# PSUM bank assignment and semaphore waits in the dilated-attention PV step and the memory cross-attention pipeline

A Trainium2 kernel in raw Bass, reviewed for correctness before it was run.

## The reference

~~~python
import jax, jax.numpy as jnp
from jax import lax
import numpy as np
D_MODEL = 1024
BATCH = 1
SEQ = 1024
DEPTH = 1
N_MEM = 256
GDN_HEADS = 4
GDN_HEAD_DIM = 128
GDN_CONV = 4
GDN_CHUNK = 64
SWA_HEADS = 8
SWA_HEAD_DIM = 64
DILATED_BRANCHES = ((128, 1), (512, 4), (2048, 16))
SWA_BLOCK = 128
MEM_HEADS = 4
MEM_HEAD_DIM = D_MODEL // MEM_HEADS
D_FF = 2816
EPS = 1e-6
GDN_W = GDN_HEADS * GDN_HEAD_DIM
SWA_W = SWA_HEADS * SWA_HEAD_DIM
MIX_W = GDN_W + SWA_W
IN_SIZES = (GDN_W, GDN_W, GDN_W, GDN_W, GDN_HEADS, GDN_HEADS, SWA_W, SWA_W, SWA_W)
IN_COLS = sum(IN_SIZES)
IN_SPLITS = tuple(int(c) for c in np.cumsum(IN_SIZES)[:-1])
kernel_name = "hybrid_gdn_dilated_alibi_macaron_sandwich"
def rms_norm(x, g):
    xf = x.astype(jnp.float32)
    y = xf * lax.rsqrt(jnp.mean(xf * xf, axis=-1, keepdims=True) + EPS)
    return (y * g.astype(jnp.float32)).astype(x.dtype)
def swiglu(x, w_gate, w_up, w_down):
    return (jax.nn.silu(x @ w_gate) * (x @ w_up)) @ w_down
def l2_normalize(x):
    return x * lax.rsqrt(jnp.sum(x * x, axis=-1, keepdims=True) + EPS)
def causal_depthwise_conv(x, w):
    c = x.shape[-1]
    return lax.conv_general_dilated(
        x, w[:, None, :].astype(x.dtype), window_strides=(1,),
        padding=((GDN_CONV - 1, 0),), dimension_numbers=("NWC", "WIO", "NWC"),
        feature_group_count=c)
def gated_delta_chunked(q, k, v, g, beta):
    b_, h_, s_, dk = q.shape
    dv = v.shape[-1]
    c = GDN_CHUNK
    n = s_ // c
    q = q.reshape(b_, h_, n, c, dk)
    k = k.reshape(b_, h_, n, c, dk)
    v = v.reshape(b_, h_, n, c, dv)
    g = jnp.cumsum(g.reshape(b_, h_, n, c), axis=-1)
    beta = beta.reshape(b_, h_, n, c)
    idx = jnp.arange(c)
    tril = idx[:, None] >= idx[None, :]
    strict = idx[:, None] > idx[None, :]
    decay = jnp.exp(jnp.where(tril, g[..., :, None] - g[..., None, :], -jnp.inf))
    k_beta = k * beta[..., None]
    v_beta = v * beta[..., None]
    a = jnp.where(strict, jnp.einsum("bhncd,bhnsd->bhncs", k_beta, k) * decay, 0.0)
    eye = jnp.eye(c, dtype=q.dtype)
    t_mat = lax.linalg.triangular_solve(eye + a, jnp.broadcast_to(eye, a.shape),
                                        left_side=True, lower=True, unit_diagonal=True)
    u = t_mat @ v_beta
    w = t_mat @ (k_beta * jnp.exp(g)[..., None])
    qk = jnp.where(tril, jnp.einsum("bhncd,bhnsd->bhncs", q, k) * decay, 0.0)
    q_dec = q * jnp.exp(g)[..., None]
    k_dec = k * jnp.exp(g[..., -1:] - g)[..., None]
    g_last = jnp.exp(g[..., -1])
    def step(state, xs):
        u_c, w_c, qk_c, qd_c, kd_c, gl_c = xs
        v_new = u_c - w_c @ state
        o_c = qd_c @ state + qk_c @ v_new
        state = state * gl_c[..., None, None] + jnp.einsum("bhcd,bhce->bhde", kd_c, v_new)
        return state, o_c
    xs = tuple(jnp.moveaxis(t, 2, 0) for t in (u, w, qk, q_dec, k_dec, g_last))
    state0 = jnp.zeros((b_, h_, dk, dv), q.dtype)
    _, o = lax.scan(step, state0, xs)
    return jnp.moveaxis(o, 0, 2).reshape(b_, h_, s_, dv)
def gdn_mixer(q, k, v, z, a, b, conv_w, a_log, dt_bias, norm_g):
    b_, s_, _ = q.shape
    qkv = jax.nn.silu(causal_depthwise_conv(jnp.concatenate([q, k, v], axis=-1), conv_w))
    q, k, v = jnp.split(qkv.astype(jnp.float32), 3, axis=-1)
    heads = lambda t: t.reshape(b_, s_, GDN_HEADS, GDN_HEAD_DIM).transpose(0, 2, 1, 3)
    q = l2_normalize(heads(q)) * (GDN_HEAD_DIM ** -0.5)
    k = l2_normalize(heads(k))
    v = heads(v)
    beta = jax.nn.sigmoid(b.astype(jnp.float32)).transpose(0, 2, 1)
    g = -jnp.exp(a_log.astype(jnp.float32)) * jax.nn.softplus(
        a.astype(jnp.float32) + dt_bias.astype(jnp.float32))
    g = g.transpose(0, 2, 1)
    o = gated_delta_chunked(q, k, v, g, beta).transpose(0, 2, 1, 3)
    zf = z.astype(jnp.float32).reshape(b_, s_, GDN_HEADS, GDN_HEAD_DIM)
    o = o * lax.rsqrt(jnp.mean(o * o, axis=-1, keepdims=True) + EPS)
    o = o * norm_g.astype(jnp.float32) * jax.nn.silu(zf)
    return o.reshape(b_, s_, GDN_W).astype(q.dtype if False else z.dtype)
def dilated_branch(q, k, v, slopes, window, dilation):
    b_, h_, s_, dh = q.shape
    d = dilation
    n_back = window // dilation
    sub_len = s_ // d
    nb = -(-sub_len // SWA_BLOCK)
    lp = nb * SWA_BLOCK
    def gather_stride(t):
        t = t.reshape(b_, h_, sub_len, d, dh).transpose(0, 1, 3, 2, 4)
        return jnp.pad(t, ((0, 0), (0, 0), (0, 0), (0, lp - sub_len), (0, 0)))
    def kv_band(t):
        tb = t.reshape(b_, h_, d, nb, SWA_BLOCK, dh)
        prev = jnp.pad(tb, ((0, 0), (0, 0), (0, 0), (1, 0), (0, 0), (0, 0)))[:, :, :, :-1]
        return jnp.concatenate([prev, tb], axis=4)
    qb = gather_stride(q).reshape(b_, h_, d, nb, SWA_BLOCK, dh)
    kb = kv_band(gather_stride(k))
    vb = kv_band(gather_stride(v))
    s = jnp.einsum("bhrnqd,bhrnkd->bhrnqk", qb, kb) * (dh ** -0.5)
    p_idx = jnp.arange(SWA_BLOCK)
    c_idx = jnp.arange(2 * SWA_BLOCK)
    blk = jnp.arange(nb)
    delta = p_idx[:, None] + SWA_BLOCK - c_idx[None, :]
    key_pos = blk[:, None] * SWA_BLOCK + c_idx[None, :] - SWA_BLOCK
    valid = (delta >= 0)[None] & (delta <= n_back)[None] & (key_pos[:, None, :] >= 0)
    alibi = -slopes[:, None, None, None, None] * (dilation * delta).astype(jnp.float32)
    s = jnp.where(valid, s + alibi, -jnp.inf)
    m = jnp.max(s, axis=-1, keepdims=True)
    e = jnp.exp(s - m)
    l = jnp.sum(e, axis=-1, keepdims=True)
    o = jnp.einsum("bhrnqk,bhrnkd->bhrnqd", e, vb) / l
    lse = (m + jnp.log(l))[..., 0]
    o = o.reshape(b_, h_, d, lp, dh)[:, :, :, :sub_len].transpose(0, 1, 3, 2, 4).reshape(b_, h_, s_, dh)
    lse = lse.reshape(b_, h_, d, lp)[:, :, :, :sub_len].transpose(0, 1, 3, 2).reshape(b_, h_, s_)
    return o, lse
def dilated_mixer(q, k, v):
    b_, s_, _ = q.shape
    heads = lambda t: t.reshape(b_, s_, SWA_HEADS, SWA_HEAD_DIM).transpose(0, 2, 1, 3).astype(jnp.float32)
    qh, kh, vh = heads(q), heads(k), heads(v)
    slopes = 2.0 ** (-8.0 * jnp.arange(1, SWA_HEADS + 1, dtype=jnp.float32) / SWA_HEADS)
    outs, lses = [], []
    for window, dilation in DILATED_BRANCHES:
        o_i, lse_i = dilated_branch(qh, kh, vh, slopes, window, dilation)
        outs.append(o_i)
        lses.append(lse_i)
    wts = jax.nn.softmax(jnp.stack(lses, axis=0), axis=0)
    o = jnp.einsum("gbhs,gbhsd->bhsd", wts, jnp.stack(outs, axis=0))
    return o.transpose(0, 2, 1, 3).reshape(b_, s_, SWA_W).astype(q.dtype)
def memory_cross_attention(h, mem_n, wq, wk, wv, wo):
    b_, s_, _ = h.shape
    m_ = mem_n.shape[1]
    q = (h @ wq).reshape(b_, s_, MEM_HEADS, MEM_HEAD_DIM)
    k = (mem_n @ wk).reshape(b_, m_, MEM_HEADS, MEM_HEAD_DIM)
    v = (mem_n @ wv).reshape(b_, m_, MEM_HEADS, MEM_HEAD_DIM)
    s = jnp.einsum("bshd,bmhd->bhsm", q, k).astype(jnp.float32) * (MEM_HEAD_DIM ** -0.5)
    p = jax.nn.softmax(s, axis=-1).astype(v.dtype)
    o = jnp.einsum("bhsm,bmhd->bshd", p, v).reshape(b_, s_, D_MODEL)
    return o @ wo
def setup_inputs(seed: int = 0) -> dict:
    key = jax.random.key(seed)
    ks = iter(jax.random.split(key, 40))
    nrm = lambda shape, fan_in: jax.random.normal(next(ks), shape, jnp.float32) * (fan_in ** -0.5)
    gain = lambda n: 1.0 + 0.05 * jax.random.normal(next(ks), (DEPTH, n), jnp.float32)
    x = jax.random.normal(next(ks), (BATCH, SEQ, D_MODEL), jnp.float32)
    mem = jax.random.normal(next(ks), (BATCH, N_MEM, D_MODEL), jnp.float32)
    a_log = jnp.log(jax.random.uniform(next(ks), (DEPTH, GDN_HEADS), jnp.float32, 1.0, 16.0))
    dt = jnp.exp(jax.random.uniform(next(ks), (DEPTH, GDN_HEADS), jnp.float32,
                                    np.log(1e-3), np.log(1e-1)))
    dt_bias = dt + jnp.log(-jnp.expm1(-dt))
    return {
        "x": x,
        "mem": mem,
        "ffn1_pre_g": gain(D_MODEL),
        "ffn1_w_gate": nrm((DEPTH, D_MODEL, D_FF), D_MODEL),
        "ffn1_w_up": nrm((DEPTH, D_MODEL, D_FF), D_MODEL),
        "ffn1_w_down": nrm((DEPTH, D_FF, D_MODEL), D_FF),
        "ffn1_post_g": gain(D_MODEL),
        "mix_pre_g": gain(D_MODEL),
        "w_in": nrm((DEPTH, D_MODEL, IN_COLS), D_MODEL),
        "gdn_conv_w": nrm((DEPTH, GDN_CONV, 3 * GDN_W), GDN_CONV),
        "gdn_a_log": a_log,
        "gdn_dt_bias": dt_bias,
        "gdn_norm_g": gain(GDN_HEAD_DIM),
        "w_out": nrm((DEPTH, MIX_W, D_MODEL), MIX_W),
        "mix_post_g": gain(D_MODEL),
        "mem_pre_g": gain(D_MODEL),
        "mem_kv_g": gain(D_MODEL),
        "mem_wq": nrm((DEPTH, D_MODEL, D_MODEL), D_MODEL),
        "mem_wk": nrm((DEPTH, D_MODEL, D_MODEL), D_MODEL),
        "mem_wv": nrm((DEPTH, D_MODEL, D_MODEL), D_MODEL),
        "mem_wo": nrm((DEPTH, D_MODEL, D_MODEL), D_MODEL),
        "mem_post_g": gain(D_MODEL),
        "ffn2_pre_g": gain(D_MODEL),
        "ffn2_w_gate": nrm((DEPTH, D_MODEL, D_FF), D_MODEL),
        "ffn2_w_up": nrm((DEPTH, D_MODEL, D_FF), D_MODEL),
        "ffn2_w_down": nrm((DEPTH, D_FF, D_MODEL), D_FF),
        "ffn2_post_g": gain(D_MODEL),
    }
def reference(x, mem, ffn1_pre_g, ffn1_w_gate, ffn1_w_up, ffn1_w_down, ffn1_post_g,
              mix_pre_g, w_in, gdn_conv_w, gdn_a_log, gdn_dt_bias, gdn_norm_g, w_out, mix_post_g,
              mem_pre_g, mem_kv_g, mem_wq, mem_wk, mem_wv, mem_wo, mem_post_g,
              ffn2_pre_g, ffn2_w_gate, ffn2_w_up, ffn2_w_down, ffn2_post_g):
    for l in range(DEPTH):
        f = swiglu(rms_norm(x, ffn1_pre_g[l]), ffn1_w_gate[l], ffn1_w_up[l], ffn1_w_down[l])
        x = x + 0.5 * rms_norm(f, ffn1_post_g[l])
        h = rms_norm(x, mix_pre_g[l])
        proj = h @ w_in[l]
        qa, ka, va, za, aa, ba, qb, kb, vb = jnp.split(proj, IN_SPLITS, axis=-1)
        o_a = gdn_mixer(qa, ka, va, za, aa, ba, gdn_conv_w[l], gdn_a_log[l], gdn_dt_bias[l], gdn_norm_g[l])
        o_b = dilated_mixer(qb, kb, vb)
        mix = jnp.concatenate([o_a, o_b], axis=-1) @ w_out[l]
        x = x + rms_norm(mix, mix_post_g[l])
        c = memory_cross_attention(rms_norm(x, mem_pre_g[l]), rms_norm(mem, mem_kv_g[l]),
                                   mem_wq[l], mem_wk[l], mem_wv[l], mem_wo[l])
        x = x + rms_norm(c, mem_post_g[l])
        f = swiglu(rms_norm(x, ffn2_pre_g[l]), ffn2_w_gate[l], ffn2_w_up[l], ffn2_w_down[l])
        x = x + 0.5 * rms_norm(f, ffn2_post_g[l])
    return x
_drawn_inputs = setup_inputs
def setup_inputs(seed=0):
    import zlib
    import numpy as np
    out = dict(_drawn_inputs(seed))
    spreads = {}
    factors = {'ffn2_pre_g': 2.937, 'ffn2_post_g': 4.208}
    for name, (base, spread) in spreads.items():
        noise = np.random.default_rng([zlib.crc32(name.encode()), seed]).standard_normal(out[name].shape)
        drawn = base * np.exp(spread * noise) if base else spread * noise
        out[name] = __import__('jax').numpy.asarray(drawn.astype(out[name].dtype))
    for name, factor in factors.items():
        out[name] = (out[name] * factor).astype(out[name].dtype)
    return out
~~~

## The kernel before

This version failed with a data race:

~~~text
PsumBankConflict: PSUM bank conflict (core 0): DVE READ(side3) and the earlier PE WRITE(side3) both use PSUM bank 7, partitions 0-31, and nothing orders them: the earlier instruction is PE instruction #4327 and engine DVE is only synchronized with PE instructions through #4310. Two engines may not access one 2048-byte PSUM bank within the same 32-partition quadrant at the same time, reads included and whether or not their bytes overlap (here partitions 0-127 on PE and 0-127 on DVE): the bank is one single-ported RAM per partition and the hardware does not arbitrate. On trn2 the NEFF runs to completion and NRT reports TRAINIUM_NC_ERROR_TYPE_PSUM_COLLISION (NRT_EXEC_COMPLETED_WITH_ERR, code 1004), a colliding read can return corrupted data and a colliding Activation or DVE write is mostly dropped; measured for every pairing of a PE write, an Activation read or write and a DVE read or write in one block, clean across quadrants and across banks. Order the two with a semaphore wait, or put them on different banks. (neuron-cc's scheduler fences such pairs, in a pass concourse does not run; Tile serializes the accesses to each PSUM bank.)
Prior Instruction I-6702 :  PE Matmult out=[dt.float32@side3_set+256:[[512, 128], [1, 64]]] in=[dt.float32@cT_72_set+3200:[[6144, 128], [1, 64]], dt.float32@arena_74_set+5248:[[8192, 128], [1, 128]]] start_tensor_calc=False stop_tensor_calc=True tile_size=(128, 128) tile_position=(0, 0)  update:S[a_out_psum]++1
[cut]
~~~

Parts that the change does not touch are left out, as marked.

~~~python
from contextlib import ExitStack
import math
import concourse.bass as bass
from concourse import mybir
F32 = mybir.dt.float32
F32R = mybir.dt.float32r
I32 = mybir.dt.int32
ACT = mybir.ActivationFunctionType
ALU = mybir.AluOpType
AXX = mybir.AxisListType.X
P = 128
D = 1024
S = 1024
NMEM = 256
KT = D // P
TOK = 512
HALVES = S // TOK
TT = TOK // P
CH = (6, 6, 6, 4)
F0 = (0, 6, 12, 18)
EPS = 1e-6
GH, GD = 4, 128
AH, AD = 8, 64
GW = GH * GD
# ... lines 25 to 28 left out
LEVELS = (2, 4, 8, 16, 32, 64)
MH, MD = 4, 256
NEG = -1.0e30
RING = 3
NBANK = 4
HT = TOK // 2
# ... lines 35 to 38 left out
MIX_PARTS = [("c", 12, 1, "a"), ("c", 4, 1, "a"), ("c", 1, 1, "a"), ("c", 8, 1, "ad"), ("r", 4, TT, "adad")]
ROW_PARTS = [("r", 4, TT, "adad")] * 2
# ... lines 41 to 44 left out
STAGES = [("km", [("c", KT, 1, "ad")]), ("vm", [("r", 4, 2, "ad")] * 2)]
# ... lines 46 to 53 left out
START = {}
DONE = []
TILE0 = {}
BANK = []
EV = []
EVC = []
TURNS = {}
# ... lines 61 to 76 left out
                        na += e == "a"
                        nd += e == "d"
                        EV.append((e, na if e == "a" else nd))
                        EVC.append((na, nd))
                    TURNS[name] = list(range(first, first + tiles))
count_stream()
NG = len(DONE)
CUTS = {(4, 2): ((0, 1), (2, 3)), (4, 3): ((0,), (1, 2), (3,)), (2, 2): ((0,), (1,)), (2, 3): ((0,), (), (1,))}
KCUT = {2: (3, 7), 3: (2, 5, 7)}
PRE_TILES = (2, 4, 4, 4, 4, 4, 4, 4, 4)
PRE_BASE = [sum(PRE_TILES[:i]) for i in range(len(PRE_TILES))]
PRE_GAIN = (4, 0, 0, 1, 1, 2, 3, 2, 3)
POST_GAIN = ("ffn1_post_g", "ffn1_post_g", "mix_post_g", "mem_post_g", "mix_post_g", "mem_post_g",
             "ffn2_post_g", "ffn2_post_g")
POST_C = (0.5, 0.5, 1.0, 1.0, 1.0, 1.0, 0.5, 0.5)
POST_FROM = ("dn003", "dn013", "out0", "o0", "out1", "o1", "dn103", "dn113")
N_IDENT = 4
N_CONST = 8 + 3 * (1 + len(LEVELS))
N_SMALL = 10
UNITS = AH * TT
BIAS_TICKS = 8
MEMO_TICKS = 18
Q0_SUB = 3
O0_SUB = 3
def mixer_ticks(h):
    t = [("ab", k, 0) for k in range(3)]
    t += [("chunk", l, k) for l in range(TT) for k in range(20)]
    t += [("last", k, 0) for k in range(3)]
    t += [("load", k, 0) for k in range(2)]
    for u in range(-2, UNITS + 1):
        parts = [""] if h == 0 else ["a", "b"]
        if h == 0:
            t.append(("att", u, "ab"))
        else:
            if u > -2:
                t.append(("att", u, "a"))
            if u < UNITS:
                t.append(("att", u, "b"))
        if u % 8 == 0 and u > 0:
            t.append(("pair", u // 8 - 1, 0))
    t += [("conv", k, 0) for k in range(2)]
    return t
MIXER = [mixer_ticks(h) for h in range(HALVES)]
def pt_count(h, u, g):
    return u if h == 0 else UNITS + 2 * u + g
def hybrid_layer(nc, t):
    ctx = ExitStack()
    with ctx:
# ... lines 125 to 134 left out
        def sem(name):
            return ctx.enter_context(nc.semaphore(name))
        K = 1024
        sm = small("sm", [P, 28, 16])
        assert cursor[0] <= 18432
        XB = 18432
        WR = XB + 16 * K
        WH = WR + 12 * K
        WL = WH + 12 * K
        HA = WL + 12 * K
        HC = HA + 32 * K
        OT = HC + 32 * K
        CZ = OT + 16 * K
        AR = CZ + 32 * K
# ... lines 149 to 199 left out
        A = [ctx.enter_context(nc.psum_tensor(f"acc{b}", [P, 512], F32)) for b in range(NBANK)]
        SB = [ctx.enter_context(nc.psum_tensor(f"side{b}", [P, 512], F32)) for b in range(4)]
        def scratch(name, shape):
            return nc.dram_tensor(name, shape, F32, kind="Internal").ap()
# ... lines 204 to 210 left out
        RES = (oT, oT, res_hc, oT, res_cz, res_cz, oT, res_cz)
        R_OF_Q = {3: 0, 4: 1, 5: 2, 6: 3, 7: 4, 8: 5}
        HALF_OF_R = (0, 1, 0, 0, 1, 1, 0, 1)
        XN = (memx, xbuf, xbuf, oT, oT, oT, oT, res_cz, res_cz)
        OPER = (ha, hb, ha, hb, ha, hc, ha, hb, hb)
        GROW = (grow_z, grow_z, grow_a, grow_c, grow_z, grow_z, grow_z, grow_z)
        JUNK_POST = (junk_z, junk_z, junk_a, junk_c, junk_z, junk_z, junk_z, junk_z)
        JUNK_PRE = (junk_z, junk_z, junk_z, junk_z, junk_z, junk_a, junk_c, junk_z, junk_z)
        PRE_BANKS = [A if q == 6 else SB for q in range(9)]
# ... lines 220 to 296 left out
        QN, KN, KD, DECAY, A_, QK_, T_, U_, AU, R_, VNEW = 0, 1, 2, 4, 5, 6, 9, 10, 11, 14, 15
        A_S = (12, 13)
# ... lines 299 to 664 left out
        def _(pe):
# ... lines 666 to 759 left out
            def mixer(h):
# ... lines 761 to 764 left out
                def chan(b, src):
                    for hd in range(GH):
                        tr = pe.transpose(SB[b][:, hd * P:(hd + 1) * P], arena[:, src, hd * P:(hd + 1) * P], ident[:])
                    tr.then_inc(delta["kqT_psum"], 1)
                def output_tr(n, l):
                    pe.wait_ge(delta["out_normed"], n + 1)
                    for hd in range(GH):
                        tr = pe.transpose(SB[2][:, hd * P:(hd + 1) * P], chunk_of(l, 2)[:, hd, :], ident[:])
                    tr.then_inc(delta["outT_psum"], 1)
                def chunk(l, k):
                    n = h * TT + l
                    v, s = (k - 5) // 2, 2 ** ((k - 5) // 2 + 1) if k >= 5 else 0
                    if k == 0:
                        if l:
                            pe.wait_ge(delta["out_sbuf"], n)
                        else:
                            pe.wait_ge(delta["beta_decay"], h + 1)
# ... lines 782 to 784 left out
                        for hd in range(GH):
                            mm = pe.matmul(SB[3][:, hd * P:(hd + 1) * P], arena[:, QN, hd * P:(hd + 1) * P], tri_u[:],
                                           start=True, stop=True)
                        mm.then_inc(delta["tok_major"], 1)
                    elif k == 2:
                        pe.wait_ge(delta["qk_normed"], 2 * n + 2)
# ... lines 791 to 794 left out
                    elif k == 3:
# ... lines 796 to 801 left out
                        for hd in range(GH):
                            hs = slice(hd * P, (hd + 1) * P)
                            pe.matmul(SB[2][:, hs], kT[:, hd, :], kT[:, hd, :], start=True, stop=True)
                            mm = pe.matmul(SB[3][:, hs], kT[:, hd, :], qT[:, hd, :], start=True, stop=True)
                        mm.then_inc(delta["kk_qk"], 1)
                    elif k == 4:
                        pe.wait_ge(delta["T_first"], n + 1)
                        for hd in range(GH):
                            hs = slice(hd * P, (hd + 1) * P)
                            tr = pe.transpose(SB[0][:, hs], arena[:, T_, hs], ident[:])
                        tr.then_inc(delta["U_psum"], 1)
                    elif 5 <= k <= 16 and k % 2:
                        m = 6 * n + v
# ... lines 815 to 819 left out
                        for hd in range(GH):
                            hs = slice(hd * P, (hd + 1) * P)
                            mm = pe.matmul(pairs_of(SB[0][:, hs], s, 1), arena[:, A_S[v % 2], hs],
                                           pairs_of(arena[:, U_, hs], s, 1), start=True, stop=True)
                        mm.then_inc(delta["AU_psum"], 1)
                        if v:
                            for hd in range(GH):
                                hs = slice(hd * P, (hd + 1) * P)
                                tr = pe.transpose(SB[2][:, hs], arena[:, U_, hs], ident[:])
                            tr.then_inc(delta["T_psum"], 1)
                    elif 5 <= k <= 16:
                        m = 6 * n + v
# ... lines 832 to 834 left out
                        for hd in range(GH):
                            hs = slice(hd * P, (hd + 1) * P)
                            mm = pe.matmul(pairs_of(SB[1][:, hs], s, 1), arena[:, T_, hs],
                                           pairs_of(arena[:, AU, hs], s, 1), start=True, stop=True)
                        mm.then_inc(delta["UAU_psum"], 1)
                    elif k == 17:
                        pe.wait_ge(delta["U_level"], 6 * n + 6)
# ... lines 842 to 844 left out
                        for hd in range(GH):
                            hs = slice(hd * P, (hd + 1) * P)
                            pe.matmul(SB[0][:, hs], chunk_of(l, 1)[:, hd, :], state[:, hd, :], start=True, stop=True)
                            mm = pe.matmul(SB[3][:, hs], chunk_of(l, 0)[:, hd, :], state[:, hd, :], start=True, stop=True)
                        mm.then_inc(delta["kS_qS"], 1)
                    elif k == 18:
                        pe.wait_ge(delta["R_ready"], n + 1)
                        for hd in range(GH):
                            hs = slice(hd * P, (hd + 1) * P)
                            mm = pe.matmul(SB[1][:, hs], arena[:, U_, hs], arena[:, R_, hs], start=True, stop=True)
                        mm.then_inc(delta["vnew_psum"], 1)
                    elif k == 19:
                        pe.wait_ge(delta["vnew_sbuf"], n + 1)
                        pe.wait_ge(delta["decay_masked"], 4 * n + 4)
                        for hd in range(GH):
                            hs = slice(hd * P, (hd + 1) * P)
                            pe.matmul(SB[0][:, hs], arena[:, KD, hs], arena[:, VNEW, hs], start=True, stop=True)
                            mm = pe.matmul(SB[2][:, hs], arena[:, QK_, hs], arena[:, VNEW, hs], start=True, stop=True)
                        mm.then_inc(delta["out_psum"], 1)
                def qk(u):
                    hd, i = u // TT, u % TT
# ... lines 866 to 874 left out
                    if h == 0 and u >= 2:
                        pe.wait_ge(attn["max"], n - 1)
                    elif h and u >= 1:
                        pe.wait_ge(attn["max"], n)
                    for hh in range(h + 1):
                        m = min(nk - hh * TT, TT) * P
                        mm = pe.matmul(score_bank(h, n, hh)[:, 0:m], qbT[rows, p, i * P:(i + 1) * P],
                                       k_ring(p)[rows, hh, 0:m], start=True, stop=True)
                    mm.then_inc(attn["scores"], 1)
                def p_transposed(u, part):
                    n = h * UNITS + u
                    nk = h * TT + u % TT + 1
                    c0 = pt_count(h, u, part)
                    pe.wait_ge(attn["probs"], n + 1)
                    if c0:
                        pe.wait_ge(attn["pT_sbuf"], c0)
                    if u >= 9:
                        pe.wait_ge(attn["outT_sbuf"], 4 * h + (u - 1) // 8)
                    src = prob_of(n)
                    for c in range(part * TT, min(nk, (part + 1) * TT)):
                        tr = pe.transpose(SB[2][:, (c % TT) * P:(c % TT + 1) * P], src[:, c * P:(c + 1) * P], ident[:])
                    tr.then_inc(attn["pT_psum"], 1)
                def pv(u):
                    hd, i = u // TT, u % TT
                    n = h * UNITS + u
                    nk = h * TT + i + 1
                    if u >= 2:
                        pe.wait_ge(attn["out_sbuf"], n - 1)
                    pe.wait_ge(attn["pT_sbuf"], pt_count(h, u, h) + 1)
                    for c in range(nk):
                        mm = pe.matmul(SB[3][:, out_cols(n)], pt_of(n)[:, c * P:(c + 1) * P],
                                       v_ring(hd // 2)[:, c, (hd % 2) * AD:(hd % 2 + 1) * AD],
                                       start=(c == 0), stop=(c == nk - 1))
                    mm.then_inc(attn["out_psum"], 1)
                for what, l, k in MIXER[h]:
                    if what == "ab":
                        if l == 0:
                            pe.wait_ge(acc_act, EV[BANK[START[f"mix{h}"] + 16]][1])
                            for i in range(TT):
                                tr = pe.transpose(SB[0][:, i * 8:i * 8 + 8], ab_of(h)[:, i * P:(i + 1) * P], ident[0:8, 0:8])
                            tr.then_inc(delta["ab_psum"], 1)
                        elif l == 2:
                            pe.wait_ge(delta["g_ready"], h + 1)
                            pe.matmul(SB[1][:, 0:16], tri_u[:], sm[:, 0, :], start=True, stop=True)
                            pe.matmul(SB[2][:, 0:16], ones[:], sm[:, 0, :], start=True, stop=True).then_inc(delta["g_sums"], 1)
                    elif what == "chunk":
                        chunk(l, k)
                    elif what == "last" and l == 2:
                        output_tr(h * TT + TT - 1, TT - 1)
# ... lines 924 to 928 left out
                            p_transposed(u, 1)
                        if "a" in k and u >= 1:
                            pv(u - 1)
                        if "b" in k and u + 2 < UNITS:
                            if u == -2:
                                pe.wait_ge(delta["gated"], (h + 1) * TT)
                            qk(u + 2)
                    elif what == "pair":
                        pe.wait_ge(attn["out_sbuf"], h * UNITS + 8 * (l + 1))
                        pe.wait_ge(attn["pT_sbuf"], pt_count(h, min(8 * (l + 1), UNITS - 1), h) + 1)
                        for i in range(TT):
                            tr = pe.transpose(SB[2][:, i * P:(i + 1) * P], onat_of(l)[:, i, :], ident[:])
                        tr.then_inc(attn["outT_psum"], 1)
                    yield
            def memory(h, B):
                def qk(u):
                    hd, i = u // TT, u % TT
                    n = h * 16 + u
                    if u >= 2:
                        pe.wait_ge(memo["probs"], n - 1)
                    for k in range(2):
                        mm = pe.matmul(B[0][:, (u % 2) * NMEM:(u % 2 + 1) * NMEM], qm[h][:, 2 * hd + k, i * P:(i + 1) * P],
                                       kmT[h][:, 2 * hd + k, :], start=(k == 0), stop=(k == 1))
                    mm.then_inc(memo["scores"], 1)
                emptied(TURNS[f"q{h}"][0])
                pe.wait_ge(mem_kv_in, 32 * (h + 1))
                qk(0)
                qk(1)
                yield
                for u in range(17):
                    n = h * 16 + u
                    if u < 16:
                        pe.wait_ge(memo["probs_normed"], n + 1)
                        if u >= 2:
                            pe.wait_ge(memo["pT_sbuf"], n - 1)
                        for c in range(2):
                            tr = pe.transpose(B[1][:, (u % 2) * NMEM + c * P:(u % 2) * NMEM + (c + 1) * P],
                                              mprob[:, u % 2, c * P:(c + 1) * P], ident[:])
                        tr.then_inc(memo["pT_psum"], 1)
                        if u + 2 < 16:
                            qk(u + 2)
                    if u and u % TT == 0:
                        hd = u // TT - 1
                        pe.wait_ge(memo["pT_sbuf"], n)
                        for d in range(2):
                            o = h * 8 + 2 * hd + d
                            if hd:
                                pe.wait_ge(memo["out_lo"], o - 1)
                            for c in range(2):
                                mm = pe.matmul(B[2 + d][:], vm[h][:, c, hd * MD + d * P:hd * MD + (d + 1) * P],
                                               mpt[:, hd % 2, c, :], start=(c == 0), stop=(c == 1))
                            mm.then_inc(memo["out_psum"], 1)
                    yield
            def ffn(f, op, c0, c1, sub, sub_dn=2):
                for c in range(c0, c1):
                    up(op, CH[c], sub)
                    dn(c, sub_dn)
            pe.wait_ge(mask_st, N_IDENT)
            for _ in norm(None, 0):
                pass
            ready(0)
            job[0] = norm(None, 1)
            for _ in range(KT):
                cgran(ha, 2, NMEM)
            for _ in range(2):
                rgroup(ha, 4, 2, 2)
            finish()
            ready(1)
            job[0] = chain(norm(None, 2), bias_job())
            ffn(0, hb, 0, 4, 2)
            finish()
            ready(2)
            job[0] = norm(0, 3)
# ... lines 1002 to 1024 left out
            for _ in memory(0, A):
                tick()
            pe.wait_ge(memo["out_lo"], 8)
            for _ in range(2):
                rgroup(hc, 4, TT, O0_SUB)
# ... lines 1030 to 1046 left out
            finish()
            pe.wait_ge(memo["out_lo"], 16)
            for _ in range(2):
                rgroup(hb, 4, TT, 2)
# ... lines 1051 to 1062 left out
        def _(act):
# ... lines 1064 to 1079 left out
            def split(j):
# ... lines 1081 to 1085 left out
                if j in (START["mix0"] + 16, START["mix1"] + 16):
                    act.activation(cview(w_hi, j)[:, :, 0:8], cview(w_raw, j)[:, :, 0:8], ACT.Copy).then_inc(w_hi_ok, 1)
                else:
                    act.activation(w_hi[:, j % RING, :], w_raw[:, j % RING, :], ACT.Copy).then_inc(w_hi_ok, 1)
            def flush():
                first, second = pend
# ... lines 1092 to 1096 left out
            def section(sub, between=None):
# ... lines 1098 to 1110 left out
                return i
            def copy_out(n, val, dst, cols=TOK):
                if EV[n][0] == "a":
                    act.wait_ge(pe_done, val)
                    act.activation(dst, A[n % NBANK][:, 0:cols], ACT.Copy).then_inc(acc_act, 1)
            def cplain(n, sub, dst_of, cols=TOK, before=None):
                for j in range(n):
# ... lines 1118 to 1242 left out
            def mixer(h):
                def chunk(l, k):
                    n = h * TT + l
                    v, s = (k - 5) // 2, 2 ** ((k - 5) // 2 + 1) if k >= 5 else 0
                    if k == 0:
                        if l:
                            act.wait_ge(delta["out_sbuf"], n)
                            act.activation(chunk_of(l - 1, 1), chunk_of(l - 1, 0), ACT.Square).then_inc(delta["out_squares"], 1)
                        act.wait_ge(delta["tok_major"], 4 * n + 1)
# ... lines 1252 to 1254 left out
                    elif k == 1:
                        act.wait_ge(delta["decay_exp"], n + 1)
                        act.activation(arena[:, DECAY, :], arena[:, QK_, :], ACT.Exp).then_inc(delta["decay"], 1)
                    elif k == 2:
                        act.wait_ge(delta["kqT_psum"], 2 * n + 1)
                        act.activation(chunk_of(l, 1), heads(SB[0][:]), ACT.Copy).then_inc(delta["kqT_sbuf"], 1)
                        act.wait_ge(delta["kqT_psum"], 2 * n + 2)
                        act.activation(chunk_of(l, 0), heads(SB[1][:]), ACT.Copy).then_inc(delta["kqT_sbuf"], 1)
                    elif k == 4:
                        act.wait_ge(delta["U_psum"], n + 1)
                        act.activation(arena[:, U_, :], SB[0][:], ACT.Copy).then_inc(delta["U_sbuf"], 1)
                    elif 5 <= k <= 16 and k % 2:
                        act.wait_ge(delta["AU_psum"], 6 * n + v + 1)
                        act.activation(pairs_of(arena[:, AU, :], s, 1), pairs_of(SB[0][:], s, 1), ACT.Copy).then_inc(delta["AU_sbuf"], 1)
                    elif k == 18:
                        act.wait_ge(delta["vnew_psum"], n + 1)
                        act.activation(arena[:, VNEW, :], SB[1][:], ACT.Copy).then_inc(delta["vnew_sbuf"], 1)
                def exp(u):
                    n = h * UNITS + u
# ... lines 1274 to 1278 left out
                def pt_copy(u, part):
# ... lines 1280 to 1282 left out
                    act.wait_ge(attn["pT_psum"], pt_count(h, u, part) + 1)
                    act.activation(pt_of(n)[:, part * TOK:part * TOK + m], SB[2][:, 0:m], ACT.Copy).then_inc(attn["pT_sbuf"], 1)
                for what, l, k in MIXER[h]:
                    if what == "ab" and l == 0:
                        act.wait_ge(delta["ab_psum"], h + 1)
                        act.activation(flat(sm[:, 16:18, :]), SB[0][:, 0:32], ACT.Copy).then_inc(delta["ab_sbuf"], 1)
                        act.wait_ge(delta["ab_exp"], 2 * h + 1)
                        act.activation(sm[:, 3, :], sm[:, 3, :], ACT.Exp)
                        act.activation(sm[:, 2, :], sm[:, 2, :], ACT.Exp).then_inc(delta["ab_exp"], 1)
                    elif what == "ab" and l == 2:
                        if h:
# ... lines 1294 to 1296 left out
                        act.activation(sm[:, 5, :], sm[:, 8, :], ACT.Exp)
                        act.activation(sm[:, 6, :], sm[:, 9, :], ACT.Exp).then_inc(delta["g_exp"], 1)
                    elif what == "chunk":
                        chunk(l, k)
                    elif what == "last" and l == 0:
                        act.wait_ge(delta["out_sbuf"], (h + 1) * TT)
                        act.activation(chunk_of(TT - 1, 1), chunk_of(TT - 1, 0), ACT.Square).then_inc(delta["out_squares"], 1)
                    elif what == "att":
                        u = l
                        if "a" in k and 0 <= u + 1 < UNITS:
                            exp(u + 1)
                        if "a" in k and 0 <= u < UNITS:
                            pt_copy(u, 0)
                        if "b" in k and h and 0 <= u < UNITS:
                            pt_copy(u, 1)
                    elif what == "pair":
                        act.wait_ge(attn["outT_psum"], 4 * h + l + 1)
                        act.activation(qbT[:, l, :], SB[2][:], ACT.Copy).then_inc(attn["outT_sbuf"], 1)
                    elif what == "conv":
                        if l == 0:
                            act.wait_ge(delta["gated"], (h + 1) * TT)
                            act.wait_ge(attn["outT_psum"], 4 * h + 4)
                            act.activation(hb[0][:, 0:4, :], zT[:], ACT.Copy).then_inc(delta["mix_hi"], 1)
                        else:
                            act.wait_ge(attn["outT_sbuf"], 4 * h + 4)
                            act.activation(hb[0][:, 4:8, :], qbT, ACT.Copy).then_inc(delta["mix_hi"], 1)
                    yield
            def memory(h, B):
                def exp(u):
                    n = h * 16 + u
                    act.wait_ge(memo["neg_max"], n + 1)
                    act.activation(mprob[:, u % 2, :], B[0][:, (u % 2) * NMEM:(u % 2 + 1) * NMEM], ACT.Exp,
                                   bias=sm[:, 25, n % 2:n % 2 + 1], scale=MD ** -0.5,
                                   accum_out=sm[:, 26, n % 2:n % 2 + 1]).then_inc(memo["probs"], 1)
                exp(0)
                yield
                for u in range(17):
                    n = h * 16 + u
                    if u < 16:
                        if u + 1 < 16:
                            if u >= 1:
                                act.wait_ge(memo["pT_psum"], n)
                            exp(u + 1)
                        act.wait_ge(memo["pT_psum"], n + 1)
                        act.activation(mpt[:, (u // TT) % 2, :, (u % TT) * P:(u % TT + 1) * P],
                                       B[1][:, (u % 2) * NMEM:(u % 2 + 1) * NMEM].rearrange("p (c q) -> p c q", c=2),
                                       ACT.Copy).then_inc(memo["pT_sbuf"], 1)
                    if u and u % TT == 0:
                        hd = u // TT - 1
                        for d in range(2):
                            o = h * 8 + 2 * hd + d
                            act.wait_ge(memo["out_psum"], o + 1)
                            dst = (hc, hb)[h][0]
                            act.activation(dst[:, 2 * hd + d, :], B[2 + d][:], ACT.Copy).then_inc(memo["out_hi"], 1)
                    yield
            act.dma_start(g_pre[:, 4, :], t["mem_kv_g"][0].rearrange("(k p) -> p k", p=P)).then_inc(gain_in[0], 16)
            first = norm(None, 0)
            for _ in range(norm_ticks(None, 0)):
                next(first, None)
            split(0)
            split(1)
            act.wait_ge(gain_in[0], 16)
            for _ in first:
                pass
            act.wait_ge(gain_in[1], 16)
            job[0] = norm(None, 1)
            cplain(KT, 2, lambda j: km_made[:, j, :], NMEM)
            rows_to(vm_made, 4, 2, 2)
            finish()
            job[0] = chain(norm(None, 2), bias_job())
            flush()
            act.wait_ge(kv_made, 32)
            ffn(0, 4, 2, oT)
            finish()
            act.wait_ge(const_in, 16 * N_SMALL)
            act.activation(neg_a[:], neg_a[:], ACT.Exp).then_inc(neg_rdy, 1)
            job[0] = norm(0, 3)
            up(0, 3, 3)
# ... lines 1375 to 1429 left out
        def _(dve):
# ... lines 1431 to 1451 left out
            def split(j):
# ... lines 1453 to 1455 left out
                if j in (START["mix0"] + 16, START["mix1"] + 16):
                    dve.tensor_tensor(cview(w_lo, j)[:, :, 0:8], cview(w_raw, j)[:, :, 0:8],
                                      cview(w_hi, j)[:, :, 0:8].bitcast(F32), ALU.subtract).then_inc(w_lo_ok, 1)
                else:
                    dve.tensor_tensor(w_lo[:, j % RING, :], w_raw[:, j % RING, :], w_hi[:, j % RING, :].bitcast(F32),
                                      ALU.subtract).then_inc(w_lo_ok, 1)
            def flush():
                first, second = pend
# ... lines 1464 to 1468 left out
            def section(sub, between=None):
# ... lines 1470 to 1482 left out
                return i
            def copy_out(n, val, dst, cols=TOK):
                if EV[n][0] == "d":
                    dve.wait_ge(pe_done, val)
# ... lines 1487 to 1639 left out
            def mixer(h):
# ... lines 1641 to 1661 left out
                def chunk(l, k):
# ... lines 1663 to 1665 left out
                    if k == 0:
# ... lines 1667 to 1669 left out
                        dve.wait_ge(delta["squares"], 2 * n + 2)
                        dve.tensor_reduce(sm[:, 10, 4:8], hv(A_), AXX, ALU.add).then_inc(delta["sumsq"], 1)
                        dve.wait_ge(delta["tok_major"], 4 * n + 4)
                        link(dve.tensor_tensor(hv(QK_), sv(3), bc_h(sm[:, 7, cs]), ALU.subtract))
# ... lines 1674 to 1686 left out
                    elif k == 3:
# ... lines 1688 to 1691 left out
                        link(dve.tensor_tensor(hv(T_), hv(A_), bc_m(m_lvl[:, 0, :]), ALU.mult))
                        dve.tensor_tensor(hv(T_), bc_m(ident[:]), hv(T_), ALU.subtract).then_inc(delta["T_first"], 1)
                        dve.tensor_tensor(hv(QK_), sv(3), hv(QK_), ALU.mult).then_inc(delta["qk_masked"], 1)
                    elif 5 <= k <= 16 and k % 2:
# ... lines 1696 to 1701 left out
                    elif 5 <= k <= 16:
                        dve.wait_ge(delta["UAU_psum"], 6 * n + v + 1)
                        u_s = pairs_of(arena[:, U_, :], s, 1)
                        dve.tensor_tensor(u_s, u_s, pairs_of(SB[1][:], s, 1), ALU.subtract).then_inc(delta["U_level"], 1)
                    elif k == 17:
                        dve.wait_ge(delta["kS_qS"], n + 1)
                        link(dve.tensor_tensor(hv(R_), sv(0), bc_h(sm[:, 15, cs]), ALU.mult))
                        dve.tensor_tensor(hv(R_), chunk_of(l, 2), hv(R_), ALU.subtract).then_inc(delta["R_ready"], 1)
                        link(dve.tensor_tensor(chunk_of(l, 0), sv(3), bc_h(sm[:, 4, cs]), ALU.mult))
                    elif k == 19:
                        dve.wait_ge(delta["out_psum"], n + 1)
                        dve.wait_ge(delta["state_decayed"], n + 1)
                        dve.tensor_tensor(state[:], state[:], sv(0), ALU.add).then_inc(delta["state_ready"], 1)
                        dve.tensor_tensor(chunk_of(l, 0), chunk_of(l, 0), sv(2), ALU.add).then_inc(delta["out_sbuf"], 1)
                def smax(u):
                    n = h * UNITS + u
# ... lines 1718 to 1727 left out
                    for hh in range(h + 1):
                        m = min(nk - hh * TT, TT) * P
                        ins = dve.tensor_tensor_reduce(sbuf[:, hh * TOK:hh * TOK + m], score_bank(h, n, hh)[:, 0:m],
                                                       bias[:, b0 + hh * TOK:b0 + hh * TOK + m], 1.0, NEG, ALU.add, ALU.max,
                                                       sm[:, 18, 2 * (n % 2) + hh:2 * (n % 2) + hh + 1])
                    ins.then_inc(attn["max"], 1)
                    dve.wait_ge(attn["max"], n + 1)
                    mx = sm[:, 18, 2 * (n % 2):2 * (n % 2) + 1]
                    if h:
                        link(dve.tensor_tensor(mx, mx, sm[:, 18, 2 * (n % 2) + 1:2 * (n % 2) + 2], ALU.max))
                    dve.tensor_scalar(sm[:, 19, n % 2:n % 2 + 1], mx, -(AD ** -0.5), None, ALU.mult).then_inc(attn["neg_max"], 1)
                def fin(u):
# ... lines 1740 to 1742 left out
                    link(dve.reciprocal(sm[:, 22, n % 4:n % 4 + 1], sm[:, 20, n % 4:n % 4 + 1]))
                    dve.wait_ge(attn["out_psum"], n + 1)
                    dve.tensor_scalar(onat_of(hd // 2)[:, i, (hd % 2) * AD:(hd % 2 + 1) * AD], SB[3][:, out_cols(n)],
                                      sm[:, 22, n % 4:n % 4 + 1], None, ALU.mult).then_inc(attn["out_sbuf"], 1)
                for what, l, k in MIXER[h]:
                    if what == "ab" and l == 0:
# ... lines 1749 to 1769 left out
                    elif what == "ab":
                        dve.wait_ge(delta["g_sums"], h + 1)
                        link(dve.tensor_copy(sm[:, 7, :], SB[1][:, 0:16]))
                        link(dve.tensor_copy(sm[:, 8, :], SB[2][:, 0:16]))
                        dve.tensor_tensor(sm[:, 9, :], sm[:, 8, :], sm[:, 7, :], ALU.subtract).then_inc(delta["g_exp"], 1)
                        if h:
                            staged(dve, h)
# ... lines 1777 to 1784 left out
                            out_sum(n, TT - 1)
                        elif l == 1:
                            out_norm(n, TT - 1)
                        else:
                            out_gate(n, TT - 1)
                    elif what == "att":
                        u = l
                        if "b" in k and u + 2 < UNITS:
                            smax(u + 2)
                        if "a" in k and u >= 1:
                            fin(u - 1)
                    elif what == "conv":
                        dve.wait_ge(delta["mix_hi"], 2 * h + l + 1)
                        src = zT[:] if l == 0 else qbT
                        dve.tensor_tensor(hb[1][:, 4 * l:4 * l + 4, :], src, hb[0][:, 4 * l:4 * l + 4, :].bitcast(F32),
                                          ALU.subtract).then_inc(delta["mix_lo"], 1)
                    yield
            def memory(h, B):
                def mx(u):
                    n = h * 16 + u
                    dve.wait_ge(memo["scores"], n + 1)
                    link(dve.tensor_reduce(sm[:, 24, n % 2:n % 2 + 1], B[0][:, (u % 2) * NMEM:(u % 2 + 1) * NMEM], AXX, ALU.max))
                    dve.tensor_scalar(sm[:, 25, n % 2:n % 2 + 1], sm[:, 24, n % 2:n % 2 + 1], -(MD ** -0.5), None, ALU.mult).then_inc(memo["neg_max"], 1)
                def normed(u):
                    n = h * 16 + u
                    dve.wait_ge(memo["probs"], n + 1)
                    link(dve.reciprocal(sm[:, 27, n % 2:n % 2 + 1], sm[:, 26, n % 2:n % 2 + 1]))
                    dve.tensor_scalar(mprob[:, u % 2, :], mprob[:, u % 2, :], sm[:, 27, n % 2:n % 2 + 1], None, ALU.mult).then_inc(memo["probs_normed"], 1)
                mx(0)
                mx(1)
                normed(0)
                yield
                for u in range(17):
                    if u < 16:
                        if u + 1 < 16:
                            normed(u + 1)
                        if u + 2 < 16:
                            mx(u + 2)
                    if u and u % TT == 0:
                        hd = u // TT - 1
                        for d in range(2):
                            o = h * 8 + 2 * hd + d
                            op = (hc, hb)[h]
                            dve.wait_ge(memo["out_hi"], o + 1)
                            dve.tensor_tensor(op[1][:, 2 * hd + d, :], B[2 + d][:], op[0][:, 2 * hd + d, :].bitcast(F32),
                                              ALU.subtract).then_inc(memo["out_lo"], 1)
                    yield
            first = norm(None, 0)
            for _ in range(norm_ticks(None, 0)):
                next(first, None)
            split(0)
            split(1)
            dve.wait_ge(gain_in[0], 16)
            for _ in first:
                pass
            dve.wait_ge(gain_in[1], 16)
            job[0] = norm(None, 1)
            cplain(KT, 2, lambda j: km_made[:, j, :], NMEM)
            rows_to(vm_made, 4, 2, 2)
            finish()
            job[0] = chain(norm(None, 2), bias_job())
            flush()
            dve.wait_ge(kv_made, 32)
            ffn(0, 4, 2, oT)
            finish()
            dve.wait_ge(const_in, 16 * N_SMALL)
            dve.wait_ge(mask_st, N_CONST)
# ... lines 1852 to 1907 left out
_INS = ["x", "mem", "ffn1_pre_g", "ffn1_w_gate", "ffn1_w_up", "ffn1_w_down", "ffn1_post_g",
# ... lines 1909 to 1911 left out
def kernel(**inputs):
# ... lines 1913 to 1917 left out
    for name in _INS:
        a = np.ascontiguousarray(inputs[name])
        arrays["in_" + name] = a
        aps[name] = nc.dram_tensor("in_" + name, a.shape, mybir.dt.from_np(a.dtype), kind="ExternalInput").ap()
    aps["out"] = nc.dram_tensor("out_x", (1, S, D), F32, kind="ExternalOutput").ap()
# ... lines 1923 to 1927 left out
~~~

## The change

The kernel runs the whole hybrid layer in raw Bass with hand-placed semaphores, and this revision keeps engines from using one PSUM bank at the same time. In the dilated attention, each PV product now waits until the previous one has been read out of `SB[3]`. In the memory cross-attention, score tiles take a bank each (`B[0]`, `B[1]`), the transposed probabilities take `B[2]`, and the two output halves of a head share `B[3]` one after the other. The second output half moves to the following tick, so the generator yields 19 times and `MEMO_TICKS` follows.

~~~diff
--- before.py
+++ after.py
@@ -94,9 +94,9 @@
 N_CONST = 8 + 3 * (1 + len(LEVELS))
 N_SMALL = 10
 UNITS = AH * TT
 BIAS_TICKS = 8
-MEMO_TICKS = 18
+MEMO_TICKS = 19
 Q0_SUB = 3
 O0_SUB = 3
 def mixer_ticks(h):
     t = [("ab", k, 0) for k in range(3)]
@@ -897,10 +897,10 @@
                 def pv(u):
                     hd, i = u // TT, u % TT
                     n = h * UNITS + u
                     nk = h * TT + i + 1
-                    if u >= 2:
-                        pe.wait_ge(attn["out_sbuf"], n - 1)
+                    if u >= 1:
+                        pe.wait_ge(attn["out_sbuf"], n)
                     pe.wait_ge(attn["pT_sbuf"], pt_count(h, u, h) + 1)
                     for c in range(nk):
                         mm = pe.matmul(SB[3][:, out_cols(n)], pt_of(n)[:, c * P:(c + 1) * P],
                                        v_ring(hd // 2)[:, c, (hd % 2) * AD:(hd % 2 + 1) * AD],
@@ -946,39 +946,37 @@
                     n = h * 16 + u
                     if u >= 2:
                         pe.wait_ge(memo["probs"], n - 1)
                     for k in range(2):
-                        mm = pe.matmul(B[0][:, (u % 2) * NMEM:(u % 2 + 1) * NMEM], qm[h][:, 2 * hd + k, i * P:(i + 1) * P],
+                        mm = pe.matmul(B[u % 2][:, 0:NMEM], qm[h][:, 2 * hd + k, i * P:(i + 1) * P],
                                        kmT[h][:, 2 * hd + k, :], start=(k == 0), stop=(k == 1))
                     mm.then_inc(memo["scores"], 1)
                 emptied(TURNS[f"q{h}"][0])
                 pe.wait_ge(mem_kv_in, 32 * (h + 1))
                 qk(0)
                 qk(1)
                 yield
-                for u in range(17):
+                for u in range(18):
                     n = h * 16 + u
                     if u < 16:
                         pe.wait_ge(memo["probs_normed"], n + 1)
-                        if u >= 2:
-                            pe.wait_ge(memo["pT_sbuf"], n - 1)
+                        if u:
+                            pe.wait_ge(memo["pT_sbuf"], n)
                         for c in range(2):
-                            tr = pe.transpose(B[1][:, (u % 2) * NMEM + c * P:(u % 2) * NMEM + (c + 1) * P],
-                                              mprob[:, u % 2, c * P:(c + 1) * P], ident[:])
+                            tr = pe.transpose(B[2][:, c * P:(c + 1) * P], mprob[:, u % 2, c * P:(c + 1) * P], ident[:])
                         tr.then_inc(memo["pT_psum"], 1)
                         if u + 2 < 16:
                             qk(u + 2)
-                    if u and u % TT == 0:
-                        hd = u // TT - 1
-                        pe.wait_ge(memo["pT_sbuf"], n)
-                        for d in range(2):
-                            o = h * 8 + 2 * hd + d
-                            if hd:
-                                pe.wait_ge(memo["out_lo"], o - 1)
-                            for c in range(2):
-                                mm = pe.matmul(B[2 + d][:], vm[h][:, c, hd * MD + d * P:hd * MD + (d + 1) * P],
-                                               mpt[:, hd % 2, c, :], start=(c == 0), stop=(c == 1))
-                            mm.then_inc(memo["out_psum"], 1)
+                    hd, d = u // TT - 1, u % TT
+                    if hd >= 0 and d < 2:
+                        o = h * 8 + 2 * hd + d
+                        pe.wait_ge(memo["pT_sbuf"], h * 16 + 4 * hd + 4)
+                        if o % 8:
+                            pe.wait_ge(memo["out_lo"], o)
+                        for c in range(2):
+                            mm = pe.matmul(B[3][:], vm[h][:, c, hd * MD + d * P:hd * MD + (d + 1) * P],
+                                           mpt[:, hd % 2, c, :], start=(c == 0), stop=(c == 1))
+                        mm.then_inc(memo["out_psum"], 1)
                     yield
             def ffn(f, op, c0, c1, sub, sub_dn=2):
                 for c in range(c0, c1):
                     up(op, CH[c], sub)
@@ -1324,31 +1322,30 @@
             def memory(h, B):
                 def exp(u):
                     n = h * 16 + u
                     act.wait_ge(memo["neg_max"], n + 1)
-                    act.activation(mprob[:, u % 2, :], B[0][:, (u % 2) * NMEM:(u % 2 + 1) * NMEM], ACT.Exp,
+                    act.activation(mprob[:, u % 2, :], B[u % 2][:, 0:NMEM], ACT.Exp,
                                    bias=sm[:, 25, n % 2:n % 2 + 1], scale=MD ** -0.5,
                                    accum_out=sm[:, 26, n % 2:n % 2 + 1]).then_inc(memo["probs"], 1)
                 exp(0)
                 yield
-                for u in range(17):
+                for u in range(18):
                     n = h * 16 + u
                     if u < 16:
                         if u + 1 < 16:
                             if u >= 1:
                                 act.wait_ge(memo["pT_psum"], n)
                             exp(u + 1)
                         act.wait_ge(memo["pT_psum"], n + 1)
                         act.activation(mpt[:, (u // TT) % 2, :, (u % TT) * P:(u % TT + 1) * P],
-                                       B[1][:, (u % 2) * NMEM:(u % 2 + 1) * NMEM].rearrange("p (c q) -> p c q", c=2),
+                                       B[2][:, 0:NMEM].rearrange("p (c q) -> p c q", c=2),
                                        ACT.Copy).then_inc(memo["pT_sbuf"], 1)
-                    if u and u % TT == 0:
-                        hd = u // TT - 1
-                        for d in range(2):
-                            o = h * 8 + 2 * hd + d
-                            act.wait_ge(memo["out_psum"], o + 1)
-                            dst = (hc, hb)[h][0]
-                            act.activation(dst[:, 2 * hd + d, :], B[2 + d][:], ACT.Copy).then_inc(memo["out_hi"], 1)
+                    hd, d = u // TT - 1, u % TT
+                    if hd >= 0 and d < 2:
+                        o = h * 8 + 2 * hd + d
+                        act.wait_ge(memo["out_psum"], o + 1)
+                        dst = (hc, hb)[h][0]
+                        act.activation(dst[:, 2 * hd + d, :], B[3][:], ACT.Copy).then_inc(memo["out_hi"], 1)
                     yield
             act.dma_start(g_pre[:, 4, :], t["mem_kv_g"][0].rearrange("(k p) -> p k", p=P)).then_inc(gain_in[0], 16)
             first = norm(None, 0)
             for _ in range(norm_ticks(None, 0)):
@@ -1802,9 +1799,9 @@
             def memory(h, B):
                 def mx(u):
                     n = h * 16 + u
                     dve.wait_ge(memo["scores"], n + 1)
-                    link(dve.tensor_reduce(sm[:, 24, n % 2:n % 2 + 1], B[0][:, (u % 2) * NMEM:(u % 2 + 1) * NMEM], AXX, ALU.max))
+                    link(dve.tensor_reduce(sm[:, 24, n % 2:n % 2 + 1], B[u % 2][:, 0:NMEM], AXX, ALU.max))
                     dve.tensor_scalar(sm[:, 25, n % 2:n % 2 + 1], sm[:, 24, n % 2:n % 2 + 1], -(MD ** -0.5), None, ALU.mult).then_inc(memo["neg_max"], 1)
                 def normed(u):
                     n = h * 16 + u
                     dve.wait_ge(memo["probs"], n + 1)
@@ -1813,22 +1810,21 @@
                 mx(0)
                 mx(1)
                 normed(0)
                 yield
-                for u in range(17):
+                for u in range(18):
                     if u < 16:
                         if u + 1 < 16:
                             normed(u + 1)
                         if u + 2 < 16:
                             mx(u + 2)
-                    if u and u % TT == 0:
-                        hd = u // TT - 1
-                        for d in range(2):
-                            o = h * 8 + 2 * hd + d
-                            op = (hc, hb)[h]
-                            dve.wait_ge(memo["out_hi"], o + 1)
-                            dve.tensor_tensor(op[1][:, 2 * hd + d, :], B[2 + d][:], op[0][:, 2 * hd + d, :].bitcast(F32),
-                                              ALU.subtract).then_inc(memo["out_lo"], 1)
+                    hd, d = u // TT - 1, u % TT
+                    if hd >= 0 and d < 2:
+                        o = h * 8 + 2 * hd + d
+                        op = (hc, hb)[h]
+                        dve.wait_ge(memo["out_hi"], o + 1)
+                        dve.tensor_tensor(op[1][:, 2 * hd + d, :], B[3][:], op[0][:, 2 * hd + d, :].bitcast(F32),
+                                          ALU.subtract).then_inc(memo["out_lo"], 1)
                     yield
             first = norm(None, 0)
             for _ in range(norm_ticks(None, 0)):
                 next(first, None)
~~~

## The check

The check is the build for the chip, then a run in the instruction-level simulator with its race detector on. The run must end, and the outputs must be finite and agree with the reference within bounds. The ways it can end:

A. it passes
B. a data race: two accesses to the same memory (SBUF, PSUM or DRAM) that nothing orders, a PSUM bank conflict among them
C. a semaphore race: a wait that different increments can meet, or an increment or clear that is not ordered with a wait and can change what the wait sees
D. deadlock or hang: instructions wait on each other for ever, whether the build finds the cycle, the simulator stops, or the run times out
E. NaN or inf turns up in an output or on the way
F. wrong values: finite, but they differ from the reference by more than the check allows
G. a read of memory that was never written or still holds another tile's data, or an access out of bounds
H. the build refuses the kernel: no space, an operand or instruction that the hardware rules do not allow, or a check of the builder such as low-precision accumulation
I. the chip stops the program with an error

## The review, before the run

The reported fault is PV of unit 1 written into `SB[3]` columns 64 onward while `fin(0)` reads columns 0 onward. The Trainium skill's PSUM page makes bank × quadrant the unit of exclusion, so disjoint columns do not help.

**PV, `SB[3]`.** `pv(u)` now waits `out_sbuf >= n`, and `fin` increments once per unit, so units 0..n-1 have been read.
- The u = 0 case of half 1 has no wait. The last `pair` of half 0 already waited for `out_sbuf` 32.
- Liveness: `pv(u-1)` at PE tick u needs `fin(u-2)` from DVE tick u-1. That needs `pv(u-2)` and, in half 0, `qk(u+1)` from PE tick u-1, so there is no cycle.
- Half 0 now has a one-tick PE-on-DVE lag here. The chunk code already relies on one (`T_first` from k=3, used at k=4).

**Other attention banks.**
- `SB[2]`: `p_transposed` waits for every earlier `pT_sbuf`, and after a pair for `outT_sbuf`. The pair waits for the copy of unit 8(l+1), capped at 31. In half 1 that is 32+16+1+1 = 50 for the first pair, which matches.
- Scores: half 1 waits for every earlier `max`. Half 0 waits two back, which suits alternating banks. `score_bank` is not shown, but several of these units ran before the earlier failure.

**Memory scores, `B[u%2]`.** `qk(u+2)` waits `probs >= n+1`, so `exp(u)` has finished reading the bank. `exp(u)` waited on `neg_max`, so `mx(u)` has finished too. DVE and ACT on one bank are ordered by `neg_max`.

**Transposes, `B[2]`.** For u ≥ 1 the wait is `pT_sbuf >= n`, so copy u-1 is done. At u = 0 the `probs_normed` wait follows ACT's earlier work through `exp(0)`, and `emptied` precedes it for the A banks.

**Output, `B[3]`.** Ticks 4, 5, 8, 9, 12, 13, 16, 17 give o = 0..7, eight per half.
- PE waits `out_lo >= o`; ACT waits `out_psum >= o+1`; DVE waits `out_hi >= o+1`. PE, ACT and DVE therefore take the bank in turn.
- o = 0 and o = 8 skip the wait. They follow the entry waits and the chain above.
- Totals stay 8 and 16, as the later `out_lo` waits expect.

**Ticks.** All three generators yield 1 + 18 = 19 times.
- PE tick u needs ACT and DVE tick u-1, ACT needs PE tick u, and DVE needs both at tick u.
- At tick 5, PE waits for `out_lo` from DVE tick 4, whose inputs come from PE and ACT tick 4. This is live.
- The old code already had a one-tick lag through `probs_normed`.

**SBUF reuse.**
- `mpt[:, hd % 2]` is rewritten from unit 4(hd+2). PE finishes reading at tick 4(hd+1)+1, and ACT's `pT_psum` wait at the rewrite orders that.
- `mprob` reuse is held by `pT_psum >= n`.
- `sm` rows 25 and 26 are held by the `probs` and `probs_normed` chains.
- `hc` and `hb` are overwritten only after `emptied` on the query projection.

**Accumulation and shapes.** Each score pair opens with `start=(k == 0)` in its own bank, and transposes do not accumulate. The output pair closes before the next opens. 256 fp32 columns and 512 columns both fit a bank. The arithmetic is unchanged. DVE reads only one PSUM operand in the subtraction.

**After memory.** PE waits `out_lo` 8 or 16 before the o projection. ACT's last `out_hi` comes after all its bank reads, so every bank is released.

**Least trusted place.** The hidden uses of `MEMO_TICKS`, and the one-tick shift of the mixer job that runs beside `memory(0, A)`. A static position assumption could turn into a race, a stall or a failed assertion. The shown code keeps all engines in step, and the constant was updated with the loop. The later norm on the A banks (`q == 6`) is also unseen. It shares its code with norms that already ran on SB.

Chances: A 70%, B 12%, C 2%, D 7%, E 1%, F 4%, G 1%, H 2%, I 1%.

Forecast: A

## The result

The version passed the check. It also gave the right result on a Trainium2 chip.

## Why

**What the earlier run shows.** The failing run named bank 7 (`side3`): a DVE read there with an earlier PE write unordered against it. The printed PE matmult writes 64 columns, closes a group (`stop_tensor_calc=True`) and increments `a_out_psum`, which fits the last matmul of a `pv`. For the bank's reader, the old code waited only `if u >= 2: pe.wait_ge(attn["out_sbuf"], n - 1)`. That let `pv(u)` write `SB[3]` while `fin(u - 1)` still read it, and unit 1 had no `out_sbuf` wait at all. Separate columns do not help, because the tool text names the whole bank within a quadrant.

**PV after the change.** `pe.wait_ge(attn["out_sbuf"], n)` holds `pv(u)` until all n earlier units have been read out of `SB[3]`. `fin` waits `attn["out_psum"] >= n + 1` before it reads, so PE and DVE alternate on the bank. Half 1 starts without the wait at u = 0, but the last pair of half 0 has already waited for `out_sbuf` 32. The stricter wait does not stall: `pv(u - 1)` at tick u needs `fin(u - 2)`, which DVE issues at tick u - 1. That needs `pv(u - 2)` from PE tick u - 1 and, in half 0, comes behind `smax(u + 1)`, which needs `qk(u + 1)` from the same PE tick (three lines of `fin` are left out). A wait for n + 1 would have `pv(u)` waiting for the `fin` that waits for it (not run).

**Memory scores.** Two units used to share `B[0]`. `qk(u)` waited for `exp(u - 2)`, which by the printed waits left `mx(u - 1)` or `exp(u - 1)` free to read the same bank; the earlier run does not report this place. Now even units use `B[0]` and odd units `B[1]`, so the unchanged wait `pe.wait_ge(memo["probs"], n - 1)` covers the last reader of the bank. `exp` waits on `neg_max`, so the DVE maximum has been read first.

**Transposes.** They all go to `B[2][:, 0:NMEM]` with `if u: pe.wait_ge(memo["pT_sbuf"], n)`, so the copy of unit u - 1 is finished. The old bound n - 1 with this single buffer would let PE overwrite a tile that ACT is still copying (not run).

**Outputs.** `B[3]` passes from PE to ACT to DVE and back: `out_psum >= o + 1`, `out_hi >= o + 1`, then `out_lo >= o`. Outputs come at u = 4, 5, 8, 9, 12, 13, 16, 17, eight per half, so the later waits for 8 and 16 are met. With the loops left at 17 trips, u = 17 would be lost, `out_lo` would stop at 7 and PE's `wait_ge(memo["out_lo"], 8)` would never be met (not run). With `out_lo` left at `o - 1`, the matmul of a head's second output could write `B[3]` while DVE still subtracts the first from it (not run).

**SBUF behind the shifted tick.** PE last reads `mpt[:, hd % 2]` at u = 4(hd + 1) + 1, and ACT first rewrites that slot at u = 4(hd + 2). The rewrite waits for `pT_psum` of its own unit, and PE issues that transpose after the read.

**What is not settled.** No run isolates one edit, so the old memory layout is not shown to fail. The uses of `MEMO_TICKS`, and the code that drives the second half of memory, are left out. The version passed with 19 yields; the printed lines do not show how these parts fit them.

## On a chip

This version also gave the right result on a Trainium2 chip, so little stays open for it. In general a simulator pass does not settle the accuracy of `ACT.Exp`: the Trainium skill's page on ScalarE activation LUTs says the engine evaluates a piecewise cubic, measured for exp on inputs in [1, 2) at up to 165 ULP off, and nothing shown says whether the simulator reproduces that.

## The review in hindsight

The forecast was right. The deciding steps were the per-bank handovers: "`pv(u)` now waits `out_sbuf >= n`" with its liveness trace, and the count "Ticks 4, 5, 8, 9, 12, 13, 16, 17 give o = 0..7, eight per half", set against waits of 8 and 16.

There are small real flaws. The opening says PV of unit 1 is written into "columns 64 onward". `out_cols` is not printed, and the tool text gives `side3_set+256` beside steps counted in elements, which points to column 256 if the offset counts elements too. The unit number is an inference from the group's shape. The verdict did not depend on either, since the whole bank is the unit of conflict.

The line "several of these units ran before the earlier failure" supports little for `score_bank`: the printed failure does not show how many units ran, and half 1's score banks had not been reached if unit 1 was the culprit. That `emptied` covers "the A banks" is not shown: its body is not printed, and the only call to `memory` printed is `memory(0, A)`.

## What to carry to other kernels

When two engines meet in PSUM, check the waits per bank and 32-partition quadrant: a double buffer made of two halves of one bank needs the wait of a single buffer, or a second bank. When a bank goes from two buffers to one, move each producer's wait up by one, let it apply from one unit earlier, and check that the reader it now waits for needs nothing that the producer's engine issues after that wait. When work is spread over more ticks, recount the loop trips, the yields of all engines and the final semaphore totals that later code waits for.
